# A change to a kernel

A Trainium2 kernel in Tile. Each change is traced through the code before it is run; then its result is given, and at the end why.

## The inputs

From the reference program:

~~~python
D_MODEL = 1024
BATCH = 1
SEQ = 1024
DEPTH = 1
MEM_LEN = 256
RMS_EPS = 1e-6
SB_HEADS = 16
SB_HEAD_DIM = 64
SB_WIDTH = SB_HEADS * SB_HEAD_DIM
SB_BLOCK = 128
SSM_EXPAND = 2
SSM_INNER = SSM_EXPAND * D_MODEL
SSM_HEAD_DIM = 64
SSM_HEADS = SSM_INNER // SSM_HEAD_DIM
SSM_GROUPS = 4
SSM_STATE = 128
SSM_CONV = 4
SSM_CHUNK = 128
SSM_CONV_DIM = SSM_INNER + 2 * SSM_GROUPS * SSM_STATE
XA_HEADS = 4
XA_HEAD_DIM = D_MODEL // XA_HEADS
FFN_HIDDEN = ((8 * D_MODEL + 767) // 768) * 256
IN_SIZES = (SB_WIDTH, SB_WIDTH, SB_WIDTH, SSM_INNER, SSM_CONV_DIM, SSM_HEADS, D_MODEL, D_MODEL)
IN_WIDTH = 3 * SB_WIDTH + SSM_INNER + SSM_CONV_DIM + SSM_HEADS + 2 * D_MODEL
kernel_name = "hybrid_stickbreak_ssd_gated_block"
_drawn_inputs = setup_inputs
def setup_inputs(seed: int = 0) -> dict:
    key = jax.random.key(seed)
    ks = jax.random.split(key, 32)
    f32 = jnp.float32
    def dense(k, shape, fan_in):
        return jax.random.normal(k, shape, f32) * (fan_in ** -0.5)
    def gain(k, shape):
        return 1.0 + 0.02 * jax.random.normal(k, shape, f32)
    dt0 = jnp.exp(jax.random.uniform(ks[5], (DEPTH, SSM_HEADS), f32,
                                     minval=math.log(1e-3), maxval=math.log(1e-1)))
    dt_bias = dt0 + jnp.log(-jnp.expm1(-dt0))
    a_log = jnp.log(jax.random.uniform(ks[6], (DEPTH, SSM_HEADS), f32, minval=1.0, maxval=16.0))
    return {
        "x": jax.random.normal(ks[0], (BATCH, SEQ, D_MODEL), f32),
        "mem": jax.random.normal(ks[1], (BATCH, MEM_LEN, D_MODEL), f32),
        "g_pre_mix": gain(ks[2], (DEPTH, D_MODEL)),
        "w_in": dense(ks[3], (DEPTH, D_MODEL, IN_WIDTH), D_MODEL),
        "conv_w": dense(ks[4], (DEPTH, SSM_CONV, SSM_CONV_DIM), SSM_CONV),
        "conv_b": 0.01 * jax.random.normal(ks[7], (DEPTH, SSM_CONV_DIM), f32),
        "dt_bias": dt_bias,
        "a_log": a_log,
        "d_skip": 1.0 + 0.1 * jax.random.normal(ks[8], (DEPTH, SSM_HEADS), f32),
        "g_ssm_norm": gain(ks[9], (DEPTH, SSM_INNER)),
        "w_br_att": dense(ks[10], (DEPTH, SB_WIDTH, D_MODEL), SB_WIDTH),
        "w_br_ssm": dense(ks[11], (DEPTH, SSM_INNER, D_MODEL), SSM_INNER),
        "w_mix_out": dense(ks[12], (DEPTH, D_MODEL, D_MODEL), D_MODEL),
        "g_post_mix": gain(ks[13], (DEPTH, D_MODEL)),
        "g_pre_xa": gain(ks[14], (DEPTH, D_MODEL)),
        "g_mem": gain(ks[15], (DEPTH, D_MODEL)),
        "w_xq": dense(ks[16], (DEPTH, D_MODEL, D_MODEL), D_MODEL),
        "w_xkv": dense(ks[17], (DEPTH, D_MODEL, 2 * D_MODEL), D_MODEL),
        "w_xo": dense(ks[18], (DEPTH, D_MODEL, D_MODEL), D_MODEL),
        "g_post_xa": gain(ks[19], (DEPTH, D_MODEL)),
        "g_pre_ffn": gain(ks[20], (DEPTH, D_MODEL)),
        "w_gu": dense(ks[21], (DEPTH, D_MODEL, 2 * FFN_HIDDEN), D_MODEL),
        "w_down": dense(ks[22], (DEPTH, FFN_HIDDEN, D_MODEL), FFN_HIDDEN),
        "g_post_ffn": gain(ks[23], (DEPTH, D_MODEL)),
    }
def setup_inputs(seed=0):
    import zlib
    import numpy as np
    out = dict(_drawn_inputs(seed))
    spreads = {}
    factors = {'conv_b': 6.044,
     'g_ssm_norm': 4.316,
     'g_post_mix': 3.446,
     'g_pre_xa': 4.465,
     'g_mem': 3.002,
     'g_post_xa': 12.957,
     'g_pre_ffn': 11.753,
     'g_post_ffn': 23.603}
    for name, (base, spread) in spreads.items():
        noise = np.random.default_rng([zlib.crc32(name.encode()), seed]).standard_normal(out[name].shape)
        drawn = base * np.exp(spread * noise) if base else spread * noise
        out[name] = __import__('jax').numpy.asarray(drawn.astype(out[name].dtype))
    for name, factor in factors.items():
        out[name] = (out[name] * factor).astype(out[name].dtype)
    return out
~~~

## The kernel

This version passes the check below. Parts that the changes do not touch are left out, as marked.

~~~python
from contextlib import ExitStack
import concourse.bass as bass
import concourse.tile as tile
from concourse import mybir
from concourse.masks import make_identity
from concourse._compat import with_exitstack
F32 = mybir.dt.float32
F32R = mybir.dt.float32r
BF16 = mybir.dt.bfloat16
AF = mybir.ActivationFunctionType
ALU = mybir.AluOpType
PSUM = bass.MemoryType.PSUM
DRAM = bass.MemoryType.DRAM
P = 128
S = 1024
D = 1024
KT = D // P
NCH = S // P
HALF = 512
EPS = 1e-6
C_Q, C_K, C_V, C_Z = 0, 1024, 2048, 3072
C_X, C_DT, C_GA = 5120, 8192, 8224
NH, HD = 16, 64
NG, GH = 4, 8
FFN = 2816
NF = FFN // P
ML = 256
@with_exitstack
def hybrid_block(ctx, tc, a, out, dbg=None):
    nc = tc.nc
    V, A, G, T = nc.vector, nc.scalar, nc.gpsimd, nc.tensor
    def pool(stack, name, bufs=1, space=None, side=None):
        kw = {} if space is None else {"space": space}
        if side is not None:
            kw["side"] = side
        if space is not DRAM:
            kw["reuse_waits"] = "tile"
        return stack.enter_context(tc.tile_pool(name=name, bufs=bufs, **kw))
    uid = [0]
    def mk(pl, shape, dt, tag, bufs=None):
        uid[0] += 1
        kw = {} if bufs is None else {"bufs": bufs}
        return pl.tile(shape, dt, tag=tag, name=f"{tag}_{uid[0]}", **kw)
    dram = pool(ctx, "scratch", 1, DRAM)
    def scr(name, shape, dt=F32):
        return dram.tile(shape, dt, tag=name, name=name)
    x_in, w_in = a["x"][0], a["w_in"][0]
    xs_d = [scr(f"xs_d{g}", [S, HALF]) for g in range(NG)]
    zs_d = scr("zs_d", [S, 2048])
# ... lines 50 to 52 left out
    v_d = [scr(f"v_d{i}", [S, 8 * P]) for i in range(2)]
    g_d = scr("g_d", [2 * D, S])
    o_d = scr("o_d", [D, S])
    acs_d = scr("acs_d", [32, S])
# ... lines 57 to 63 left out
    turn = [0]
    def hi_sb(o, i, eng=None):
        if eng is None:
            turn[0] += 1
            eng = "pa"[turn[0] % 2]
        if eng == "p":
            G.tensor_scalar(o, i, 1.0, 0.0, ALU.mult, ALU.add)
        elif eng == "v":
            V.tensor_copy(o, i)
        else:
            A.activation(o, i, AF.Copy)
    def lo_of(o, i, hi, eng=V):
        eng.tensor_tensor(o, i, hi.bitcast(F32), ALU.subtract)
    def mm3(ps, sh, sl, mh, ml, start, stop):
        T.matmul(ps, sh, mh, start=start, stop=False)
        T.matmul(ps, sh, ml, start=False, stop=False)
        T.matmul(ps, sl, mh, start=False, stop=stop)
    def load_split(wp, src, shape, rb=3, eng=None):
        raw = mk(wp, shape, F32, "wraw", bufs=rb)
        nc.sync.dma_start(raw, src)
        hi = mk(wp, shape, F32R, "whi")
        lo = mk(wp, shape, F32R, "wlo")
        hi_sb(hi, raw, eng)
        lo_of(lo, raw, hi)
        return hi, lo
    def colblock(w, c0, n=P):
        return w[:, c0:c0 + n].rearrange("(k p) f -> p k f", p=P)
    cp = pool(ctx, "const")
# ... lines 92 to 101 left out
    r0 = 0
    for nm, n in (("conv_b", 24),):
        nc.sync.dma_start(prm2[r0:r0 + n, :], a[nm][0].rearrange("(f p) -> f p", p=P))
        rows[nm] = r0
        r0 += n
    prmT = mk(cp, [P, 256], F32, "prmT")
    with tc.tile_pool(name="ps_prm", bufs=2, space=PSUM) as pp:
        for i, t in enumerate((prm1, prm2)):
            ps = mk(pp, [P, P], F32, "pprm")
            T.transpose(ps, t, ident)
            V.tensor_copy(prmT[:, i * P:(i + 1) * P], ps)
    pst0.close()
    def pcol(nm, k):
        c = P + rows[nm] + k
        return prmT[:, c:c + 1]
    def cw(t, f):
        return prmT[:, t * 24 + f:t * 24 + f + 1]
# ... lines 119 to 122 left out
    stats = pool(ctx, "stats", 16)
    def rstd_of(ms):
        r = mk(stats, [P, 1], F32, "rstd")
        G.tensor_scalar(r, ms, EPS, None, ALU.add)
        G.tensor_tensor(r, r, mhalf, ALU.pow)
        return r
    def pre_norm(psp, xt, yt, gbc, outs):
        ms = mk(stats, [P, 1], F32, "ms")
        A.activation(yt, xt, AF.Square, scale=D ** -0.5, accum_out=ms)
        V.scalar_tensor_tensor(yt, xt, rstd_of(ms), gbc, ALU.mult, ALU.mult)
        for kh, (hi, lo) in enumerate(outs):
            pt = mk(psp, [P, 4, P], F32, "tr")
            for k in range(4):
                T.transpose(pt[:, k, :], yt[:, (kh * 4 + k) * P:(kh * 4 + k + 1) * P], ident)
            A.activation(hi, pt, AF.Copy)
            V.tensor_tensor(lo, pt, hi.bitcast(F32), ALU.subtract)
    def load_gain(pl, nm):
        t = mk(pl, [P, D], F32, nm)
        nc.sync.dma_start(t, a[nm][0].partition_broadcast(P))
        return t
    def winograd_weights(rawp, sfp, swp, loads):
        r0 = mk(rawp, [P, 4, 2, P], F32, "wr")
        r1 = mk(rawp, [P, 4, 2, P], F32, "wr")
# ... lines 146 to 148 left out
        a11, a21, a12, a22 = r0[:, :, 0], r0[:, :, 1], r1[:, :, 0], r1[:, :, 1]
        s1, s2, s3, s4 = [mk(sfp, [P, 4, P], F32, "sf") for _ in range(4)]
        G.tensor_tensor(s1, a21, a22, ALU.add)
        G.tensor_tensor(s2, s1, a11, ALU.subtract)
        G.tensor_tensor(s3, a11, a21, ALU.subtract)
        G.tensor_tensor(s4, a12, s2, ALU.subtract)
        ws = []
        for t in (a11, s1, s2, a12, s3, s4, a22):
            w = mk(swp, [P, 4, P], F32R, "swh"), mk(swp, [P, 4, P], F32R, "swl")
            hi_sb(w[0], t, "a")
            lo_of(w[1], t, w[0])
            ws.append(w)
        return ws
    def acc3(ps, w, b, first, last):
        for k in range(4):
            T.matmul(ps, w[0][:, k, :], b[0][:, k, :], start=first and k == 0, stop=False, skip_group_check=True)
            T.matmul(ps, w[0][:, k, :], b[1][:, k, :], start=False, stop=False, skip_group_check=True)
            T.matmul(ps, w[1][:, k, :], b[0][:, k, :], start=False, stop=last and k == 3, skip_group_check=True)
    def winograd_pair(psp, ws, hb, y):
        wa11, ws1, ws2, wa12, ws3, ws4, wa22 = ws
        pa_, pc_ = mk(psp, [P, HALF], F32, "mm"), mk(psp, [P, HALF], F32, "mm")
        acc3(pa_, wa11, hb["b11"], True, False)
        A.activation(y[0][0], pa_, AF.Copy)
        acc3(pc_, ws1, hb["t1"], True, False)
        A.activation(y[1][1], pc_, AF.Copy)
        acc3(pa_, ws2, hb["t2"], False, False)
        A.activation(y[0][1], pa_, AF.Copy)
        pb_ = mk(psp, [P, HALF], F32, "mm")
        acc3(pb_, wa12, hb["b21"], True, True)
        V.tensor_tensor(y[0][0], y[0][0], pb_, ALU.add)
        acc3(pa_, ws3, hb["t3"], False, False)
        V.tensor_tensor(y[1][1], y[1][1], pa_, ALU.add)
        acc3(pc_, ws4, hb["b22"], False, True)
        V.tensor_tensor(y[0][1], y[0][1], pc_, ALU.add)
        acc3(pa_, wa22, hb["t4"], False, True)
        return pa_
    HB = ("b11", "b21", "b22", "t1")
    HT = ("t2", "t3", "t4")
    with ExitStack() as pa:
        hp_ = pool(pa, "hT")
        hb = {n: tuple(mk(hp_, [P, 4, HALF], F32R, n + s) for s in "hl") for n in HB}
        pa2 = ExitStack()
        hp2_ = pool(pa2, "hT2")
        hb.update({n: tuple(mk(hp2_, [P, 4, HALF], F32R, n + s) for s in "hl") for n in HT})
        with ExitStack() as p1:
            t4 = pool(p1, "t4x0", 4)
            tt = pool(p1, "tcomb", 4)
            bt = pool(p1, "b12t", 2)
            mp = pool(p1, "memp")
            mt4 = pool(p1, "t4mem", 2)
            wp = pool(p1, "w1", 2, side="right")
            psp = pool(p1, "ps1", 2, PSUM)
            gm = load_gain(mp, "g_mem")
            mh = mk(mp, [P, KT, ML], F32R, "mh")
            mlo = mk(mp, [P, KT, ML], F32R, "ml")
            def normed(src, gbc):
                xt = mk(t4, [P, D], F32, "x4")
                nc.sync.dma_start(xt, src)
                yt = mk(t4, [P, D], F32, "x4")
                ms = mk(stats, [P, 1], F32, "ms")
                A.activation(yt, xt, AF.Square, scale=D ** -0.5, accum_out=ms)
                V.scalar_tensor_tensor(yt, xt, rstd_of(ms), gbc, ALU.mult, ALU.mult)
                return yt
            def turned(yt, kh):
                pt = mk(psp, [P, 4, P], F32, "tr", bufs=4)
                for k in range(4):
                    T.transpose(pt[:, k, :], yt[:, (kh * 4 + k) * P:(kh * 4 + k + 1) * P], ident)
                return pt
            for m in range(2):
                yt = normed(a["mem"][0][m * P:(m + 1) * P, :], gm)
                for kh in range(2):
                    pt = turned(yt, kh)
                    ks, cs = slice(kh * 4, kh * 4 + 4), slice(m * P, (m + 1) * P)
                    A.activation(mh[:, ks, cs], pt, AF.Copy)
                    V.tensor_tensor(mlo[:, ks, cs], pt, mh[:, ks, cs].bitcast(F32), ALU.subtract)
            gx = load_gain(mp, "g_pre_mix")
            def chunk_pair(c):
                cs = slice(c * P, (c + 1) * P)
                ya, yb = [normed(x_in[i * P:(i + 1) * P, :], gx) for i in (c, c + 4)]
                x11, x21, x12, x22 = turned(ya, 0), turned(ya, 1), turned(yb, 0), turned(yb, 1)
                def put(nm, t):
                    hi, lo = (x[:, :, cs] for x in hb[nm])
                    A.activation(hi, t, AF.Copy)
                    V.tensor_tensor(lo, t, hi.bitcast(F32), ALU.subtract)
                put("b11", x11)
                bh = mk(bt, [P, 4, P], F32R, "b12")
                bl = mk(bt, [P, 4, P], F32R, "b12")
                A.activation(bh, x12, AF.Copy)
                V.tensor_tensor(bl, x12, bh.bitcast(F32), ALU.subtract)
                nc.sync.dma_start(hb_d[0][:, :, cs], bh.bitcast(F32))
                nc.sync.dma_start(hb_d[1][:, :, cs], bl.bitcast(F32))
                t1, t2, t3, t4_ = [mk(tt, [P, 4, P], F32, "tc") for _ in range(4)]
                A.activation(t1, x12, AF.Copy)
                V.tensor_tensor(t3, x22, t1, ALU.subtract)
                V.tensor_tensor(t1, t1, x11, ALU.subtract)
                put("b22", x22)
                V.tensor_tensor(t2, x22, t1, ALU.subtract)
                put("b21", x21)
                V.tensor_tensor(t4_, x21, t2, ALU.subtract)
                for nm, t in (("t1", t1), ("t3", t3), ("t2", t2), ("t4", t4_)):
                    put(nm, t)
            for f in range(KT):
                whi, wlo = load_split(wp, colblock(a["w_xkv"][0], f * P), [P, KT, P], 3)
                pk = mk(psp, [P, HALF], F32, "mm", bufs=4)
                for k in range(KT):
                    mm3(pk[:, :ML], whi[:, k, :], wlo[:, k, :], mh[:, k, :], mlo[:, k, :], k == 0, k == KT - 1)
                ko = mk(mt4, [P, HALF], F32, "ko")
                A.activation(ko[:, :ML], pk[:, :ML], AF.Copy)
                nc.sync.dma_start(kT_d[:, f, :], ko[:, :ML])
                if f % 2 == 1:
                    chunk_pair(f // 2)
            for n in range(2):
                pv = [mk(psp, [P, HALF], F32, "mm", bufs=4) for m in range(2)]
                for kk in range(4):
                    src = a["w_xkv"][0][kk * 256:(kk + 1) * 256, D + n * HALF:D + (n + 1) * HALF].rearrange("(k p) f -> p k f", p=P)
                    whi, wlo = [t.rearrange("p (k2 r) f -> p k2 (r f)", k2=2) for t in load_split(wp, src, [P, 2, HALF], 3)]
                    for m in range(2):
                        for k in range(2 * kk, 2 * kk + 2):
                            mm3(pv[m], mh[:, k, m * P:(m + 1) * P], mlo[:, k, m * P:(m + 1) * P], whi[:, k % 2, :], wlo[:, k % 2, :], k == 0, k == KT - 1)
                for m in range(2):
                    vo = mk(mt4, [P, HALF], F32, "ko")
                    A.activation(vo, pv[m], AF.Copy)
                    nc.sync.dma_start(vx_d[m * P:(m + 1) * P, n * HALF:(n + 1) * HALF], vo)
        with ExitStack() as p1:
# ... lines 273 to 275 left out
            op = pool(p1, "zo", 2)
            psp = pool(p1, "psz", 4, PSUM)
            def block(r0, c0):
                ts = []
                for j in range(2):
                    t = mk(rp, [P, 2, HALF], F32, "zr")
                    nc.sync.dma_start(t, w_in[r0 + j * 256:r0 + (j + 1) * 256, c0:c0 + HALF].rearrange("(k p) f -> p k f", p=P))
                    ts.append(t)
                return ts
            def put_z(c, i, x):
                sg = mk(op, [P, S], F32, "zo")[:, 0:HALF]
                A.activation(sg, x, AF.Sigmoid)
                V.tensor_tensor(sg, x, sg, ALU.mult)
                nc.sync.dma_start(zs_d[c * P:(c + 1) * P, i * HALF:(i + 1) * HALF], sg)
            def put_v(c, i, x):
                vt = mk(op, [P, 8, P], F32R, "zo")
                xv = x.rearrange("p (h d) -> p h d", d=HD)
                A.activation(vt[:, :, 0:HD], xv, AF.Copy)
                V.tensor_tensor(vt[:, :, HD:P], xv, vt[:, :, 0:HD].bitcast(F32), ALU.subtract)
                nc.sync.dma_start(v_d[i][c * P:(c + 1) * P, :], vt.rearrange("p h d -> p (h d)").bitcast(F32))
            def token_major(j, c0, put, i0):
                a11 = block(0, c0)
                a21 = block(0, c0 + HALF)
# ... lines 299 to 301 left out
                def both(fn):
                    for q in range(2):
                        fn(q)
                def product(ps, ts, nm, first, last):
                    for q in range(2):
                        for r in range(2):
# ... lines 308 to 318 left out
                def bank(x):
                    return [mk(psp, [P, HALF], F32, banks[x]) for _ in range(4)]
# ... lines 321 to 372 left out
        with ExitStack() as p1:
# ... lines 374 to 380 left out
            def adjacent(c0):
                def loads(r, kh):
                    yield r.rearrange("p k b f -> p k (b f)"), w_in[kh * 512:(kh + 1) * 512, c0:c0 + 2 * P].rearrange("(k p) f -> p k f", p=P)
                return loads
            pend = []
            def tail(f, acc):
                dst = xs_d[f // 4][:, (f % 4) * P:(f % 4 + 1) * P] if f < 16 else bt_d[f - 16]
                for half in range(2):
                    pt = mk(ps1, [P, HALF], F32, "tr")
                    for c in range(4):
                        cc = half * 4 + c
                        T.transpose(pt[:, c * P:(c + 1) * P], acc[:, cc * P:(cc + 1) * P], ident)
                    st = mk(t2, [P, HALF], F32, "b2")
                    A.activation(st, pt, AF.Copy)
                    nc.sync.dma_start(dst[half * HALF:(half + 1) * HALF].rearrange("(c p) f -> p c f", p=P),
                                      st.rearrange("p (c f) -> p c f", f=P))
            def conv(f, y):
                acc = mk(t4, [P, S], F32, "b4")
                A.activation(acc, y, AF.Identity, scale=cw(3, f), bias=pcol("conv_b", f))
                for sh in (1, 2, 3):
                    V.scalar_tensor_tensor(acc[:, sh:], y[:, :S - sh], cw(3 - sh, f), acc[:, sh:], ALU.mult, ALU.add)
                A.activation(y, acc, AF.Sigmoid)
                G.tensor_tensor(acc, acc, y, ALU.mult)
                if 16 <= f < 20:
# ... lines 405 to 407 left out
                else:
                    pend.append((f, acc))
            def gate(f, y):
                A.activation(y, y, AF.Sigmoid)
                nc.sync.dma_start(g_d[f * P:(f + 1) * P, :], y)
            def pair(c0, f, fin):
                ws = winograd_weights(rp, sfp, swp, adjacent(c0))
                y = [mk(t4, [P, S], F32, "b4") for _ in range(2)]
                ys = [[t[:, 0:HALF], t[:, HALF:S]] for t in y]
                p = winograd_pair(psp, ws, hb, ys)
                while pend:
                    tail(*pend.pop(0))
                A.activation(ys[1][0], p, AF.Copy)
                fin(f, y[0])
                fin(f + 1, y[1])
            jobs = [(C_X + f * P, f, conv) for f in list(range(16, 24, 2)) + list(range(0, 16, 2))]
            gts = [(C_GA + f * P, f, gate) for f in range(0, 16, 2)]
            order = []
            for i in range(4):
                order += [jobs[3 * i], gts[2 * i], jobs[3 * i + 1], gts[2 * i + 1], jobs[3 * i + 2]]
            for j in order[::-1]:
                pair(*j)
            while pend:
                tail(*pend.pop(0))
            b12 = tuple(mk(hp_, [P, 4, HALF], F32R, "t1" + s) for s in "hl")
            for i in range(2):
                nc.sync.dma_start(b12[i].bitcast(F32), hb_d[i])
            quarters = [[hb["b11"], b12], [hb["b21"], hb["b22"]]]
            def hT(k, half):
                return tuple(t[:, k % 4, :] for t in quarters[k // 4][half])
            wd = mk(t2, [P, HALF], F32, "b2")[:, 0:256].rearrange("p (k f) -> p k f", k=KT)
            nc.sync.dma_start(wd, colblock(w_in, C_DT, 32))
            wdh, wdl = [mk(swp, [P, 4, P], F32R, n)[:, 0:2].rearrange("p a (k f) -> p (a k) f", f=32) for n in ("swh", "swl")]
            hi_sb(wdh, wd, "a")
            lo_of(wdl, wd, wdh)
            dtb = mk(cp, [32, 1], F32, "dtb")
            nc.sync.dma_start(dtb, a["dt_bias"][0].unsqueeze(1))
            aneg = mk(cp, [P, 1], F32, "aneg")
            for q in range(4):
                nc.sync.dma_start(aneg[q * 32:(q + 1) * 32], a["a_log"][0].unsqueeze(1))
            A.activation(aneg, aneg, AF.Exp)
            QT = S // 4
            da, db = [mk(t4, [P, S], F32, "b4") for _ in range(2)]
            u, e, rc, q_ = [da[:, i * QT:(i + 1) * QT] for i in range(4)]
            keep = db[:, 0:QT]
            for half in range(2):
                ps = mk(psp, [P, HALF], F32, "mm")
                for k in range(KT):
                    mm3(ps[0:32], wdh[:, k, :], wdl[:, k, :], *hT(k, half), k == 0, k == KT - 1)
                for j in range(2):
                    q = half * 2 + j
                    V.tensor_scalar(u[q * 32:(q + 1) * 32], ps[0:32, j * QT:(j + 1) * QT], dtb, None, ALU.add)
            V.scalar_tensor_tensor(e, u, -1.0, u, ALU.mult, ALU.max)
            A.activation(e, e, AF.Exp, scale=-1.0)
            V.tensor_scalar(rc, e, 2.0, None, ALU.add)
            V.reciprocal(rc, rc)
# ... lines 464 to 488 left out
            V.tensor_scalar(nacm, acm, -1.0, None, ALU.mult)
            V.tensor_tensor(wm, cdm, acm, ALU.subtract)
            A.activation(wm, wm, AF.Exp)
            V.tensor_tensor(wm, wm, dtm, ALU.mult)
            A.activation(cdm, cdm, AF.Exp)
        pa2.close()
        with ExitStack() as p2:
            vp = pool(p2, "vp", 2, side="right")
            nbp = pool(p2, "nb", 2, side="right")
            t2 = pool(p2, "t2b", 2, side="right")
            cb_ = pool(p2, "cst2", 1, side="right")
            bp = pool(p2, "beta", 4, side="right")
            wt = pool(p2, "wt", 4, side="right")
            qk = pool(p2, "qk", 4, side="right")
            wp = pool(p2, "w2", 2, side="right")
            psm = pool(p2, "psm", 3, PSUM)
            psc = pool(p2, "psc", 2, PSUM)
            pst = pool(p2, "pst", 2, PSUM)
            psv = pool(p2, "psv", 1, PSUM)
            mask = mk(cb_, [P, S], BF16, "mask")
            V.memset(mask, 0.0)
            G.affine_select(mask[:, S - P:], mask[:, S - P:], [[-1, P]], ALU.is_gt, 1.0, base=0, channel_multiplier=1)
            def dense(c0, evac):
                st = {}
                def first():
                    st["w"] = load_split(wp, colblock(w_in, c0), [P, KT, P], 1)
                def part(half, kk):
                    def run():
                        if kk == 0:
                            st["ps"] = mk(psm, [P, HALF], F32, "mm")
                        whi, wlo = st["w"]
                        for k in range(kk * 4, kk * 4 + 4):
                            mm3(st["ps"], whi[:, k, :], wlo[:, k, :], *hT(k, half), k == 0, k == KT - 1)
                        if kk == 1:
                            evac(st["ps"], half)
                    return run
                return [first, part(0, 0), part(0, 1), part(1, 0), part(1, 1)]
            heads = {}
            def qk_proj(hp):
                for j in range(2):
                    heads[2 * hp + j] = {}
                def ev_q(ps, half):
                    sl = slice(half * HALF, (half + 1) * HALF)
                    for j in range(2):
                        hd = heads[2 * hp + j]
                        if half == 0:
                            hd["q"] = mk(qk, [P, S], F32R, "qs")
                        pj = ps[j * HD:(j + 1) * HD]
                        q = hd["q"]
                        A.activation(q[0:HD, sl], pj, AF.Copy)
                        V.tensor_tensor(q[HD:P, sl], pj, q[0:HD, sl].bitcast(F32), ALU.subtract)
                def ev_k(ps, half):
                    sl = slice(half * HALF, (half + 1) * HALF)
                    for j in range(2):
                        hd = heads[2 * hp + j]
                        if half == 0:
                            hd["kh"] = mk(qk, [P, S], F32R, "kh")
                            hd["kl"] = mk(qk, [P, S], F32R, "kl")
                        pj = ps[j * HD:(j + 1) * HD]
                        kh, kl = hd["kh"], hd["kl"]
                        A.activation(kh[0:HD, sl], pj, AF.Copy)
                        V.tensor_tensor(kl[0:HD, sl], pj, kh[0:HD, sl].bitcast(F32), ALU.subtract)
                        nc.sync.dma_start(kh[HD:P, sl].bitcast(F32), kh[0:HD, sl].bitcast(F32))
                        nc.sync.dma_start(kl[HD:P, sl].bitcast(F32), kl[0:HD, sl].bitcast(F32))
                return dense(C_Q + hp * P, ev_q), dense(C_K + hp * P, ev_k)
            def scores(h, half, tb, betas):
                def run():
                    hd = heads[h]
                    b = half * 4 + tb
                    L = (b + 1) * P
                    beta = mk(bp, [P, (half + 1) * HALF], F32, f"beta{half}")
                    nb = mk(nbp, [P, S], F32, "nb")
                    betas.append(beta)
                    for s0 in range(0, L, HALF):
                        s1 = min(L, s0 + HALF)
                        ps = mk(psc, [P, HALF], F32, "sc")[:, :s1 - s0]
                        T.matmul(ps, hd["q"][:, b * P:(b + 1) * P], hd["kh"][:, s0:s1], start=True, stop=False)
                        T.matmul(ps, hd["q"][:, b * P:(b + 1) * P], hd["kl"][:, s0:s1], start=False, stop=True)
                        A.activation(nb[:, s0:s1], ps, AF.Sigmoid, scale=-(HD ** -0.5))
                        A.activation(beta[:, s0:s1], ps, AF.Sigmoid, scale=HD ** -0.5)
                    V.tensor_tensor_scan(nb[:, 0:L][:, ::-1], nb[:, 0:L][:, ::-1], mask[:, S - L:][:, ::-1], 1.0, ALU.mult, ALU.max)
                    G.tensor_tensor(beta[:, :L - 1], beta[:, :L - 1], nb[:, 1:L], ALU.mult)
                    G.affine_select(beta[:, L - P:L], beta[:, L - P:L], [[-1, P]], ALU.is_gt, 0.0, base=0, channel_multiplier=1)
                return run
            ots = {}
            def values(h, half, betas):
                st = {}
                ni = 4 * (half + 1)
                def tr(i):
                    if i == 0:
                        if half == 0:
                            vt = mk(vp, [P, NCH, P], F32R, "v")
                            nc.sync.dma_start(vt.bitcast(F32), v_d[h // 8][:, (h % 8) * P:(h % 8 + 1) * P].rearrange("(c p) d -> p c d", p=P))
                            heads[h]["v"] = vt
                    t0 = max(0, i - 4 * half)
                    pt = mk(pst, [P, HALF], F32, "tr")
                    for tb in range(t0, 4):
                        T.transpose(pt[:, tb * P:(tb + 1) * P], betas[tb][:, i * P:(i + 1) * P], ident)
                    wh = mk(wt, [P, HALF], F32R, "wth")
                    wl = mk(wt, [P, HALF], F32R, "wtl")
                    A.activation(wh[:, t0 * P:], pt[:, t0 * P:], AF.Copy)
                    V.tensor_tensor(wl[:, t0 * P:], pt[:, t0 * P:], wh[:, t0 * P:].bitcast(F32), ALU.subtract)
                    st[i] = (wh, wl, t0 * P)
                def av(i):
                    if i == 0:
                        st["po"] = mk(psv, [P, HALF], F32, "av")
                    po, vt = st["po"], heads[h]["v"]
                    wh, wl, off = st[i]
                    T.matmul(po[:, off:], vt[:, i, :], wh[:, off:], start=i == 0, stop=False)
                    T.matmul(po[:, off:], vt[:, i, :], wl[:, off:], start=False, stop=i == ni - 1)
                    if i == ni - 1:
                        hp, j = h // 2, h % 2
                        if (hp, half) not in ots:
                            ots[hp, half] = mk(t2, [P, HALF], F32, "oT")
                        o = ots[hp, half]
                        tmp = mk(t2, [P, HALF], F32, "gt")[0:HD]
                        A.activation(tmp, po[HD:P], AF.Copy)
                        V.tensor_tensor(o[j * HD:(j + 1) * HD], po[0:HD], tmp, ALU.add)
                        if j == 1:
                            nc.sync.dma_start(o_d[hp * P:(hp + 1) * P, half * HALF:(half + 1) * HALF], o)
                def step(i):
                    def run():
                        if i < ni:
                            tr(i)
                        if i > 1:
                            av(i - 2)
                    return run
                return [step(i) for i in range(ni + 2)]
            def interleave(*lists):
                items = []
                for n, (l, a0, a1) in enumerate(lists):
                    for i, f in enumerate(l):
                        items.append((a0 + (a1 - a0) * (i + 0.5) / len(l), n, f))
                for _, _, f in sorted(items, key=lambda t: t[:2]):
                    f()
            def qk_quanta(hp):
                if hp >= NH // 2:
                    return [[]] * 4
                q, k = qk_proj(hp)
                return [q[:3], q[3:] + k[:1], k[1:3], k[3:]]
            for q in qk_quanta(0):
                for f in q:
                    f()
            NM = 2 * NH
            betas = {m: [] for m in range(NM)}
            nxt = qk_quanta(1)
            interleave(([scores(0, 0, tb, betas[0]) for tb in range(4)], 0, 0.7), (nxt[0], 0, 1))
            for m in range(NM):
                h, half = m // 2, m % 2
                hp, r = m // 4, m % 4
                s1 = [scores((m + 1) // 2, (m + 1) % 2, tb, betas[m + 1]) for tb in range(4)] if m + 1 < NM else []
                if r == 3:
                    nxt = qk_quanta(hp + 2)
                interleave((values(h, half, betas[m]), 0, 1), (s1, 0, 0.7), (nxt[(r + 1) % 4], 0, 1))
    accp = pool(ctx, "a8", 4)
    acc_ = [mk(accp, [P, 2, S], F32, "a8") for _ in range(4)]
    acc = [acc_[f // 2][:, f % 2, :] for f in range(KT)]
    with ExitStack() as p3:
        gb = pool(p3, "gbs", 2)
        sm = pool(p3, "smp", 2)
        t4 = pool(p3, "s4p", 4)
        t2 = pool(p3, "s2p", 16)
        wp = pool(p3, "w3", 3)
        ot = pool(p3, "ots", 2)
        ps = pool(p3, "ps3", 1, PSUM)
        def bc(t, c, g, n=HD):
            return t[:, c, g * GH:(g + 1) * GH].unsqueeze(2).to_broadcast([P, GH, n])
        def v3(t, n=HD):
            return t.rearrange("p (h d) -> p h d", d=n)
        grp = {}
        chk = {}
        def open_group(g):
            d = grp[g] = {}
            d["gng"] = mk(gb, [P, HALF], F32, "gng")
            nc.sync.dma_start(d["gng"], a["g_ssm_norm"][0][g * HALF:(g + 1) * HALF].partition_broadcast(P))
        def prep(n):
# ... lines 665 to 668 left out
            rows_ = slice(c * P, (c + 1) * P)
            seg = d["seg"] = mk(t4, [P, GH, P], F32, "s4")
            nc.sync.dma_start(seg, acs_d[g * GH:(g + 1) * GH, rows_].partition_broadcast(P))
            bfm = mk(sm, [P, P], F32, "bfm")
            nc.sync.dma_start(bfm, bf_d[g][:, rows_])
            cfm = d["cfm"] = mk(sm, [P, P], F32, "cfm", bufs=5)
            nc.sync.dma_start(cfm, cf_d[g][:, rows_])
            xs = d["xs"] = mk(t2, [P, HALF], F32, "s2")
            nc.sync.dma_start(xs, xs_d[g][rows_, :])
            pm = mk(ps, [P, P], F32, "pm")
# ... lines 679 to 781 left out
        NN = NG * NCH
# ... lines 783 to 802 left out
    def big_weight(wb, w):
        wh, wl = [], []
        for k in range(KT):
            raw = mk(wb, [P, D], F32, "wraw", bufs=2)
            nc.sync.dma_start(raw, w[k * P:(k + 1) * P, :])
            wh.append(mk(wb, [P, D], F32R, "bh"))
            wl.append(mk(wb, [P, D], F32R, "bl"))
            hi_sb(wh[k], raw)
            lo_of(wl[k], raw, wh[k])
        return wh, wl
    x1 = ExitStack()
    wbig = pool(x1, "wbigA", 8)
    with ExitStack() as p4:
        wp = pool(p4, "w4", 2)
        op = pool(p4, "oatt")
        t2 = pool(p4, "t2m", 6)
        ps = pool(p4, "ps4", 4, PSUM)
# ... lines 820 to 843 left out
        wmix = big_weight(wbig, a["w_mix_out"][0])
    def out_proj(half, act, w, t4, psp, x_src, x_dst, gpost, gpre, nxt):
        wh, wl = w
        for ci in range(4):
# ... lines 848 to 868 left out
    t4 = pool(xt4, "t4x", 3, side="right")
    psx = ExitStack()
    psp = pool(psx, "psx", 2, PSUM)
    def quad(pl, tag):
        return [tuple(mk(pl, [P, 4, HALF], F32R, tag) for _ in range(2)) for _ in range(2)]
    def wq_load(rawp, tag, src, rb=None):
        raw = mk(rawp, [P, KT, P], F32, tag, rb)
        nc.sync.dma_start(raw, src)
        hi = mk(wq, [P, KT, P], F32R, "qhi")
        lo = mk(wq, [P, KT, P], F32R, "qlo")
        hi_sb(hi, raw)
        lo_of(lo, raw, hi)
        return hi, lo
    def proj(w, act):
        pq = mk(psp, [P, HALF], F32, "mm")
        for k in range(KT):
            hi, lo = act[k // 4]
            mm3(pq, w[0][:, k, :], w[1][:, k, :], hi[:, k % 4, :], lo[:, k % 4, :], k == 0, k == KT - 1)
        return pq
# ... lines 888 to 891 left out
        for half in range(2):
# ... lines 893 to 984 left out
    NSTD = 2
    with ExitStack() as q4:
        rp = pool(q4, "rawf", 3)
        t2 = pool(q4, "t2f", 6)
        tx = pool(q4, "tx", 2)
        wst = pool(q4, "wst", 2)
        psp = pool(q4, "psf", 8, PSUM)
        def gated(f, half, gate, up):
            sg = mk(t2, [P, HALF], F32, "t2")
            A.activation(sg, gate, AF.Sigmoid)
            V.tensor_tensor(sg, sg, gate, ALU.mult)
            V.tensor_tensor(sg, sg, up, ALU.mult)
            nc.sync.dma_start(gu_d[f * P:(f + 1) * P, half * HALF:(half + 1) * HALF], sg)
        def standard(f):
            ws = [wq_load(rp, "wraw", colblock(w_gu, c0 + f * P)) for c0 in (0, FFN)]
            for half in range(2):
                gate, up = [proj(w, hf[half]) for w in ws]
                gated(f, half, gate, up)
        b11, b21 = hf[0]
        b12, b22 = hf[1]
        t1, t2_, t3 = [tuple(mk(pl, [P, 4, HALF], F32R, tag) for _ in range(2))
                       for pl, tag in ((h2, "h2"), (h2, "h2"), (tx, "tx"))]
        def whole(pair, k, eng):
            t = mk(t2, [P, HALF], F32, "t2")
            eng.tensor_tensor(t, pair[0][:, k, :].bitcast(F32), pair[1][:, k, :].bitcast(F32), ALU.add)
            return t
        def split(t, pair, k):
            hi_sb(pair[0][:, k, :], t, "a")
            lo_of(pair[1][:, k, :], t, pair[0][:, k, :])
        def combos(k):
            x11, x12, x22 = whole(b11, k, G), whole(b12, k, V), whole(b22, k, G)
            V.tensor_tensor(x11, x12, x11, ALU.subtract)
            split(x11, t1, k)
            G.tensor_tensor(x12, x22, x12, ALU.subtract)
            split(x12, t3, k)
            V.tensor_tensor(x22, x22, x11, ALU.subtract)
            split(x22, t2_, k)
# ... lines 1022 to 1031 left out
        def strassen(f):
# ... lines 1033 to 1053 left out
            ss = [tuple(x[:, i] for x in s4) for i in range(4)]
            def product(ps, w, b, first, last):
                for k in range(4):
                    T.matmul(ps, w[0][:, k, :], b[0][:, k, :], start=first and k == 0, stop=False, skip_group_check=True)
                    T.matmul(ps, w[0][:, k, :], b[1][:, k, :], start=False, stop=False, skip_group_check=True)
                    T.matmul(ps, w[1][:, k, :], b[0][:, k, :], start=False, stop=last and k == 3, skip_group_check=True)
            def keep(ps):
                t = mk(t2, [P, HALF], F32, "t2")
                A.activation(t, ps, AF.Copy)
                return t
# ... lines 1064 to 1086 left out
        t4 = pool(q5, "t4f", 3)
# ... lines 1088 to 1093 left out
        for gi, fs in enumerate(groups):
# ... lines 1095 to 1128 left out
        for nm, t in loc.items():
            if nm in dbg:
                nc.sync.dma_start(dbg[nm], t)
_INS = ["x", "mem", "g_pre_mix", "w_in", "conv_w", "conv_b", "dt_bias", "a_log", "d_skip", "g_ssm_norm",
        "w_br_att", "w_br_ssm", "w_mix_out", "g_post_mix", "g_pre_xa", "g_mem", "w_xq", "w_xkv", "w_xo",
        "g_post_xa", "g_pre_ffn", "w_gu", "w_down", "g_post_ffn"]
def kernel(**inputs):
# ... lines 1136 to 1142 left out
    for name in _INS:
        v = _np.ascontiguousarray(inputs[name])
        arrays[f"in_{name}_dram"] = v
        args[name] = nc.dram_tensor(f"in_{name}_dram", v.shape, _mybir.dt.from_np(v.dtype), kind="ExternalInput").ap()
    out = nc.dram_tensor("out_0_dram", (1, S, D), F32, kind="ExternalOutput").ap()
# ... lines 1148 to 1152 left out
~~~

## The check

Each version is built for the chip and then run in the instruction-level simulator with its race detector on. The run must end, and the outputs must be finite and agree with the reference within bounds. A version can fail by a data race, a semaphore race, a deadlock, NaN or inf, wrong values, a read of memory that it has not written, or a refusal by the build. The simulator fills memory that was never written with NaN and refuses most reads of bytes that still belong to an earlier tile. Tile gives a tile its slot at its first write; tiles of one tag take their slots in the order in which the code first writes them, while other ready work may be reordered; a deadlock over slots is found when the kernel is built.

## Change 1, to the kernel above

~~~diff
--- before.py
+++ after.py
@@ -75,9 +75,10 @@
     def lo_of(o, i, hi, eng=V):
         eng.tensor_tensor(o, i, hi.bitcast(F32), ALU.subtract)
     def mm3(ps, sh, sl, mh, ml, start, stop):
-        T.matmul(ps, sh, mh, start=start, stop=False)
+        first = T.matmul(ps, sh, mh, start=start, stop=False)
         T.matmul(ps, sh, ml, start=False, stop=False)
         T.matmul(ps, sl, mh, start=False, stop=stop)
+        return first
     def load_split(wp, src, shape, rb=3, eng=None):
         raw = mk(wp, shape, F32, "wraw", bufs=rb)
         nc.sync.dma_start(raw, src)
@@ -159,6 +160,9 @@
             lo_of(w[1], t, w[0])
             ws.append(w)
         return ws
+    def issue_behind(ins, mark):
+        tc.add_manual_dep(ins.ins, mark.ins.name,
+                          mybir.DependencyInfo(mybir.DependencyClass.NoSync, mybir.DependencyReason.DATA), reason="order")
     def acc3(ps, w, b, first, last):
         for k in range(4):
             T.matmul(ps, w[0][:, k, :], b[0][:, k, :], start=first and k == 0, stop=False, skip_group_check=True)
@@ -184,6 +188,7 @@
         return pa_
     HB = ("b11", "b21", "b22", "t1")
     HT = ("t2", "t3", "t4")
+    LATE_GATES = 4
     with ExitStack() as pa:
         hp_ = pool(pa, "hT")
         hb = {n: tuple(mk(hp_, [P, 4, HALF], F32R, n + s) for s in "hl") for n in HB}
@@ -204,11 +209,11 @@
             def normed(src, gbc):
                 xt = mk(t4, [P, D], F32, "x4")
                 nc.sync.dma_start(xt, src)
-                yt = mk(t4, [P, D], F32, "x4")
+                junk = mk(mt4, [P, D], BF16, "junk")
                 ms = mk(stats, [P, 1], F32, "ms")
-                A.activation(yt, xt, AF.Square, scale=D ** -0.5, accum_out=ms)
-                V.scalar_tensor_tensor(yt, xt, rstd_of(ms), gbc, ALU.mult, ALU.mult)
-                return yt
+                A.activation(junk, xt, AF.Square, scale=D ** -0.5, accum_out=ms)
+                V.scalar_tensor_tensor(xt, xt, rstd_of(ms), gbc, ALU.mult, ALU.mult)
+                return xt
             def turned(yt, kh):
                 pt = mk(psp, [P, 4, P], F32, "tr", bufs=4)
                 for k in range(4):
@@ -226,10 +231,10 @@
                 cs = slice(c * P, (c + 1) * P)
                 ya, yb = [normed(x_in[i * P:(i + 1) * P, :], gx) for i in (c, c + 4)]
                 x11, x21, x12, x22 = turned(ya, 0), turned(ya, 1), turned(yb, 0), turned(yb, 1)
-                def put(nm, t):
+                def put(nm, t, eng=V):
                     hi, lo = (x[:, :, cs] for x in hb[nm])
                     A.activation(hi, t, AF.Copy)
-                    V.tensor_tensor(lo, t, hi.bitcast(F32), ALU.subtract)
+                    eng.tensor_tensor(lo, t, hi.bitcast(F32), ALU.subtract)
                 put("b11", x11)
                 bh = mk(bt, [P, 4, P], F32R, "b12")
                 bl = mk(bt, [P, 4, P], F32R, "b12")
@@ -246,7 +251,7 @@
                 put("b21", x21)
                 V.tensor_tensor(t4_, x21, t2, ALU.subtract)
                 for nm, t in (("t1", t1), ("t3", t3), ("t2", t2), ("t4", t4_)):
-                    put(nm, t)
+                    put(nm, t, G)
             for f in range(KT):
                 whi, wlo = load_split(wp, colblock(a["w_xkv"][0], f * P), [P, KT, P], 3)
                 pk = mk(psp, [P, HALF], F32, "mm", bufs=4)
@@ -421,11 +426,17 @@
                 fin(f, y[0])
                 fin(f + 1, y[1])
             jobs = [(C_X + f * P, f, conv) for f in list(range(16, 24, 2)) + list(range(0, 16, 2))]
-            gts = [(C_GA + f * P, f, gate) for f in range(0, 16, 2)]
-            order = []
-            for i in range(4):
-                order += [jobs[3 * i], gts[2 * i], jobs[3 * i + 1], gts[2 * i + 1], jobs[3 * i + 2]]
-            for j in order[::-1]:
+            gts = [(C_GA + f * P, f, gate) for f in range(0, 16 - LATE_GATES, 2)]
+            order = [(-(-(i + 0.5) / len(l)), n, j) for n, l in enumerate((jobs, gts)) for i, j in enumerate(l)]
+            order = [t[2] for t in sorted(order, key=lambda t: t[:2])]
+            order.remove(gts[-1])
+            order.append(gts[-1])
+            wd = mk(t2, [P, HALF], F32, "b2")[:, 0:256].rearrange("p (k f) -> p k f", k=KT)
+            nc.sync.dma_start(wd, colblock(w_in, C_DT, 32))
+            wdh, wdl = [mk(t2, [P, KT, 32], F32R, n, bufs=1) for n in ("wdh", "wdl")]
+            hi_sb(wdh, wd, "a")
+            lo_of(wdl, wd, wdh)
+            for j in order:
                 pair(*j)
             while pend:
                 tail(*pend.pop(0))
@@ -435,11 +446,6 @@
             quarters = [[hb["b11"], b12], [hb["b21"], hb["b22"]]]
             def hT(k, half):
                 return tuple(t[:, k % 4, :] for t in quarters[k // 4][half])
-            wd = mk(t2, [P, HALF], F32, "b2")[:, 0:256].rearrange("p (k f) -> p k f", k=KT)
-            nc.sync.dma_start(wd, colblock(w_in, C_DT, 32))
-            wdh, wdl = [mk(swp, [P, 4, P], F32R, n)[:, 0:2].rearrange("p a (k f) -> p (a k) f", f=32) for n in ("swh", "swl")]
-            hi_sb(wdh, wd, "a")
-            lo_of(wdl, wd, wdh)
             dtb = mk(cp, [32, 1], F32, "dtb")
             nc.sync.dma_start(dtb, a["dt_bias"][0].unsqueeze(1))
             aneg = mk(cp, [P, 1], F32, "aneg")
@@ -501,13 +507,16 @@
             wt = pool(p2, "wt", 4, side="right")
             qk = pool(p2, "qk", 4, side="right")
             wp = pool(p2, "w2", 2, side="right")
-            psm = pool(p2, "psm", 3, PSUM)
-            psc = pool(p2, "psc", 2, PSUM)
+            psm = pool(p2, "psm", 2, PSUM)
+            psc = pool(p2, "psc", 3, PSUM)
             pst = pool(p2, "pst", 2, PSUM)
             psv = pool(p2, "psv", 1, PSUM)
             mask = mk(cb_, [P, S], BF16, "mask")
             V.memset(mask, 0.0)
             G.affine_select(mask[:, S - P:], mask[:, S - P:], [[-1, P]], ALU.is_gt, 1.0, base=0, channel_multiplier=1)
+            marks = []
+            PIN = 8
+            FQ = 1
             def dense(c0, evac):
                 st = {}
                 def first():
@@ -517,12 +526,14 @@
                         if kk == 0:
                             st["ps"] = mk(psm, [P, HALF], F32, "mm")
                         whi, wlo = st["w"]
-                        for k in range(kk * 4, kk * 4 + 4):
-                            mm3(st["ps"], whi[:, k, :], wlo[:, k, :], *hT(k, half), k == 0, k == KT - 1)
-                        if kk == 1:
+                        for k in range(kk * FQ, kk * FQ + FQ):
+                            ins = mm3(st["ps"], whi[:, k, :], wlo[:, k, :], *hT(k, half), k == 0, k == KT - 1)
+                            if k == kk * FQ and len(marks) >= PIN:
+                                issue_behind(ins, marks[-PIN])
+                        if kk == KT // FQ - 1:
                             evac(st["ps"], half)
                     return run
-                return [first, part(0, 0), part(0, 1), part(1, 0), part(1, 1)]
+                return [first] + [part(half, kk) for half in range(2) for kk in range(KT // FQ)]
             heads = {}
             def qk_proj(hp):
                 for j in range(2):
@@ -551,6 +562,12 @@
                         nc.sync.dma_start(kh[HD:P, sl].bitcast(F32), kh[0:HD, sl].bitcast(F32))
                         nc.sync.dma_start(kl[HD:P, sl].bitcast(F32), kl[0:HD, sl].bitcast(F32))
                 return dense(C_Q + hp * P, ev_q), dense(C_K + hp * P, ev_k)
+            def gate_proj(gi):
+                def ev(ps, half):
+                    gt = mk(t2, [P, HALF], F32, "gt")
+                    A.activation(gt, ps, AF.Sigmoid)
+                    nc.sync.dma_start(g_d[gi * P:(gi + 1) * P, half * HALF:(half + 1) * HALF], gt)
+                return dense(C_GA + gi * P, ev)
             def scores(h, half, tb, betas):
                 def run():
                     hd = heads[h]
@@ -563,7 +580,7 @@
                         s1 = min(L, s0 + HALF)
                         ps = mk(psc, [P, HALF], F32, "sc")[:, :s1 - s0]
                         T.matmul(ps, hd["q"][:, b * P:(b + 1) * P], hd["kh"][:, s0:s1], start=True, stop=False)
-                        T.matmul(ps, hd["q"][:, b * P:(b + 1) * P], hd["kl"][:, s0:s1], start=False, stop=True)
+                        marks.append(T.matmul(ps, hd["q"][:, b * P:(b + 1) * P], hd["kl"][:, s0:s1], start=False, stop=True))
                         A.activation(nb[:, s0:s1], ps, AF.Sigmoid, scale=-(HD ** -0.5))
                         A.activation(beta[:, s0:s1], ps, AF.Sigmoid, scale=HD ** -0.5)
                     V.tensor_tensor_scan(nb[:, 0:L][:, ::-1], nb[:, 0:L][:, ::-1], mask[:, S - L:][:, ::-1], 1.0, ALU.mult, ALU.max)
@@ -571,6 +588,7 @@
                     G.affine_select(beta[:, L - P:L], beta[:, L - P:L], [[-1, P]], ALU.is_gt, 0.0, base=0, channel_multiplier=1)
                 return run
             ots = {}
+            LAG = 3
             def values(h, half, betas):
                 st = {}
                 ni = 4 * (half + 1)
@@ -595,7 +613,7 @@
                     po, vt = st["po"], heads[h]["v"]
                     wh, wl, off = st[i]
                     T.matmul(po[:, off:], vt[:, i, :], wh[:, off:], start=i == 0, stop=False)
-                    T.matmul(po[:, off:], vt[:, i, :], wl[:, off:], start=False, stop=i == ni - 1)
+                    marks.append(T.matmul(po[:, off:], vt[:, i, :], wl[:, off:], start=False, stop=i == ni - 1))
                     if i == ni - 1:
                         hp, j = h // 2, h % 2
                         if (hp, half) not in ots:
@@ -610,10 +628,10 @@
                     def run():
                         if i < ni:
                             tr(i)
-                        if i > 1:
-                            av(i - 2)
+                        if i >= LAG:
+                            av(i - LAG)
                     return run
-                return [step(i) for i in range(ni + 2)]
+                return [step(i) for i in range(ni + LAG)]
             def interleave(*lists):
                 items = []
                 for n, (l, a0, a1) in enumerate(lists):
@@ -625,7 +643,8 @@
                 if hp >= NH // 2:
                     return [[]] * 4
                 q, k = qk_proj(hp)
-                return [q[:3], q[3:] + k[:1], k[1:3], k[3:]]
+                n = KT // FQ + 1
+                return [q[:n], q[n:] + k[:1], k[1:n], k[n:]]
             for q in qk_quanta(0):
                 for f in q:
                     f()
@@ -633,13 +652,18 @@
             betas = {m: [] for m in range(NM)}
             nxt = qk_quanta(1)
             interleave(([scores(0, 0, tb, betas[0]) for tb in range(4)], 0, 0.7), (nxt[0], 0, 1))
+            late = [f for gi in range(16 - LATE_GATES, 16) for f in gate_proj(gi)]
             for m in range(NM):
                 h, half = m // 2, m % 2
                 hp, r = m // 4, m % 4
                 s1 = [scores((m + 1) // 2, (m + 1) % 2, tb, betas[m + 1]) for tb in range(4)] if m + 1 < NM else []
                 if r == 3:
                     nxt = qk_quanta(hp + 2)
-                interleave((values(h, half, betas[m]), 0, 1), (s1, 0, 0.7), (nxt[(r + 1) % 4], 0, 1))
+                dn = nxt[(r + 1) % 4]
+                if m >= NM - 6:
+                    n = -(-len(late) // (NM - m))
+                    dn, late = late[:n], late[n:]
+                interleave((values(h, half, betas[m]), 0, 1), (s1, 0, 0.7), (dn, 0, 1))
     accp = pool(ctx, "a8", 4)
     acc_ = [mk(accp, [P, 2, S], F32, "a8") for _ in range(4)]
     acc = [acc_[f // 2][:, f % 2, :] for f in range(KT)]
~~~

### Trace

1. Hunks in order.
- `mm3` returns its first matmul.
- `issue_behind`: a manual NoSync edge.
- `LATE_GATES = 4`.
- `normed`: Square writes bf16 "junk" in `mt4`; the norm is in place on `xt` ("x4").
- `put` takes `eng`; t1, t3, t2, t4 use G.
- `gts` shrinks to 6 pairs, the order ascends, and `wd`/`wdh`/`wdl` move ahead of the loop, `wdh`/`wdl` under new tags.
- `psm` 2, `psc` 3; `marks`, PIN 8, FQ 1.
- `dense`: 1 + 16 quanta, the 16 each with a manual edge once `len(marks) >= PIN`.
- `gate_proj`: g_d rows 1536..2047 through tag "gt".
- `scores` and `av` append marks; LAG 3.
- `qk_quanta` is re-sliced; `late` is spread over m = 26..31.

2. `normed`. Is `xt` overwritten before Square reads it? The V instruction needs `rstd_of(ms)`, and `ms` comes from the Square. That read precedes the write. "x4" now takes 2 of 4 slots per `chunk_pair`. Is the statistic rounded by the bf16 output? The Trainium skill, "ScalarE activation tables: per-element evaluation and per-set limits", states that the accumulator adds the fp32 results. "junk" is never read and costs 2 × 2 KiB; the total for p1 cannot be formed, since lines 119 to 122 are left out.

3. `put(nm, t, G)`. GpSimd cannot reach PSUM. The four `t` come from `mk(tt, [P, 4, P], F32, "tc")`, which is SBUF; `hi` and `lo` are SBUF slices of `hb`. The PSUM sources x11, x22, x21 keep `eng=V`. G reads `hi` as F32 and writes an F32R `lo`; `hi_sb` with "p" already gives G an F32R output, by `tensor_scalar`. Whether `tensor_tensor` on G accepts that output, the Trainium skill does not say. A small doubt stays here.

4. Order. `-(-(i + 0.5) / len(l))` is (i + 0.5)/len, ascending. All 12 jobs and 6 gates are kept; gate f = 10 goes last. The last conv is f = 14; its `pend` entries are flushed inside the final gate pair or by the trailing `while pend`. Can "b4" run out? A conv pair with full `pend` holds 2 old acc, 2 y; the tails release the old acc before `fin` takes 2 new. The tails wait only on "tr" and "b2". The slot count of `t4` is in lines left out. The old order also had conv after conv (jobs[3], jobs[2] reversed: jobs[3*i+2] next to jobs[3*i+3]), with f = 2 then 0 of the pending type nearby, so a peak of 4 live plus turnover is not raised by the reorder.

5. Moved `wd`. It takes one "b2" slot, is read by `hi_sb` and `lo_of`, then is free for the tails. `wdh`, `wdl` are [128, 8, 32], 1 KiB each, bufs=1 under their own tags, fully written before `mm3(ps[0:32], wdh[:, k, :], ...)`. They no longer compete for "swh"/"swl".

6. PSUM in p2: 2 + 3 + 2 + 1 = 8 banks. Does "mm" with 2 slots block? Half 0 is evacuated at kk = 7, before half 0 of the next tile pair is needed; only one "mm" group is open in program order. Groups: k = kk, start at 0, stop at 7, each on its own bank, interleaved with other banks.

7. Re-slicing. n = 9, lists have 17 items: q[:9] is load plus half 0, q[9:] + k[:1] is half 1 plus load, k[1:9], k[9:]. All are covered. For head pair 1: nxt[0] before the loop, nxt[1..3] at m = 0..2, and the scores of head 2 are issued at m = 3. The keys are complete one trip earlier.

8. Direction of the manual edge. `tc.add_manual_dep(ins.ins, mark.ins.name, ...)` has the signature (from_inst, to name). Two readings exist. Reading one: `ins` depends on `mark`, as the name `issue_behind` intends and as `issue_after` words it, an edge to the earlier instruction from the later one. Then every edge points back in program order, since `marks[-PIN]` was traced earlier, and no cycle forms. Reading two: `mark` waits for `ins`. Then slots would chain: an earlier score mark waiting on a later dense matmul, whose "mm" slot waits on an evacuation into "kh" with 4 slots, which waits on old heads' scores. That could close a cycle. The dependent instruction is passed as an object and the dependency by name, which fits reading one. Marks count: the prelude for hp 0 has `len(marks) < 8`, so no edge; later ones index validly. Both ends are on TensorE, so no semaphore is involved.

9. LAG 3 against "wth"/"wtl" with 4 slots. Step i writes tile i, then av(i−3) runs. Step 3: tiles 0..3 live, av(0) frees 0. Step 4: tile 4 needs the slot of tile 0, freed in step 3. Exactly 4 suffice. For ni = 4: steps 0..6, av(0..3) at 3..6; for ni = 8: steps 0..10, av(7) at 10. All tiles are consumed before the next `values`. `av(0)` has off = 0 and start=True over the full bank.

10. Late gates. `late` has 4 × 17 = 68 quanta. `nxt` becomes empty at m = 27 (hp + 2 = 8). At m = 26, r = 2, `nxt` was set at m = 23 to `qk_quanta(7)`, and `dn = nxt[3] = k[9:]`: half 1 of the K projection for heads 14 and 15. The condition `m >= NM - 6` is 26 >= 26, true. `dn, late = late[:n], late[n:]` replaces `dn`. Is k[9:] issued elsewhere? No line does so. In the old code m = 26 ran `nxt[3]`. So `ev_k(ps, 1)` never runs for hp = 7, and `kh[:, 512:1024]`, `kl[:, 512:1024]` of heads 14 and 15 are never written.

11. Following it. m = 27 issues scores of head 14, half 0: L ≤ 512, only written columns. m = 28 issues scores(14, 1, 0): b = 4, L = 640, s0 = 512, reading `hd["kh"][:, 512:640]`. The "kh" tag has 4 slots and head 14 is the 15th tile, so the slot earlier held another head's key, probably head 10. Those bytes still belong to that earlier tile, and the simulator refuses the read.

12. Remaining late checks. Shares are 12, 12, 11, 11, 11, 11 = 68. Gates 12..15 cover g_d rows 1536..2047, with rows 0..1535 from `gate`. "gt" has 2 slots, each use short-lived. The dropped quanta leave no open PSUM group, as k half 0 ends at m = 25. "whi" for K is freed after its last traced read. The reader of g_d is in lines left out.

13. Weighing. The missing half of K for heads 14 and 15 is certain on every schedule and is met at m = 28 as a read of bytes of an earlier tile. A build refusal (space, G writing F32R) or a cycle from the edge direction would come first, but both are only possible. The forecast is the refused read.

Verdict before the run: it reads memory that it has not written, or goes out of bounds (chance of passing: 2 in 100).

### Result

The version read memory that it had not written, or went out of bounds.

~~~text
RuntimeError: Attempt to read data for sbuf tensor kh_2131_10012 (id: 1583) accessed memory that's potentially conflicting with
  - kh_1819_8800 (line 43, id: 1383)
~~~

## Trying a fix

Steps 10 and 11 found it: the read of `kh_2131_10012`, in bytes of the earlier tile `kh_1819_8800`, fits the key half dropped at m = 26. A repair must issue `nxt[3]` before the scores issued at m = 28; starting `late` at m = 27, where `nxt` is empty, drops nothing.

~~~diff
--- before.py
+++ after.py
@@ -661,5 +661,5 @@
                     nxt = qk_quanta(hp + 2)
                 dn = nxt[(r + 1) % 4]
-                if m >= NM - 6:
+                if m >= NM - 5:
                     n = -(-len(late) // (NM - m))
                     dn, late = late[:n], late[n:]
~~~

At m = 26 `dn` stays `k[9:]`, so both key tiles of heads 14 and 15 are whole before the scores issued at m = 28. The 68 late quanta fall as 14, 14, 14, 13, 13 over m = 27..31, all issued, with no new tile or tag. The remaining risk is a fault after the old stopping point, such as in the late gates or their reader, whose lines are left out. It weighs little. Chance of passing: 90 in 100.

The patched version passed the check.

The run confirms that the key half was the fault and that nothing after the old stopping point fails; the patched version was not run on a chip. It cures the fault, with no added order. It gives up one trip of the spread: m = 26 carries no late gates. The hunks passed together, so none is proven alone, and the run does not show which reading of the manual edge holds.

## Why change 1 failed

The rule comes from the check: most reads of bytes that still belong to an earlier tile are refused. Before the change, every trip issued `nxt[(r + 1) % 4]`, so each of the four lists of a head pair ran once. By the code, a chip would use stale keys and give wrong attention for tokens 513..1023 of heads 14 and 15 (not run).

The trace in hindsight. Steps 10 and 11 decided it, and both hold. The guess "probably head 10" in step 11 agrees with the `uid` gap of 312, which is the number of `mk` calls of two head pairs (2 × (2 × 70 + 16)). Step 4 rested on the left-out slot count of `t4`, step 8 on a guess at the edge direction, step 2 on an unformed space total, and step 12 on an unseen reader of `g_d`. The failing version was built and ran, so no refusal for space or for G writing F32R arose, and no cycle. The patched version keeps those lines and passes, which settles them for the build and simulator only.

To carry over. When new work is placed into the tail trips of a software-pipelined loop by overwriting the variable that holds queued work, run the boundary trip by hand and confirm that the overwritten list is empty there or that its work is issued elsewhere before it is needed.
